# A change to a kernel

A Trainium2 kernel in Tile for eight cores. Each change is traced through the code before it is run; then its result is given, and at the end why.

## The inputs

From the reference program:

~~~python
D_MODEL = 1024
BATCH = 1
SEQ = 1024
DEPTH = 1
CHUNK = 64
HEAD_DIM = 64
RWKV_WIDTH = D_MODEL // 2
RWKV_HEADS = RWKV_WIDTH // HEAD_DIM
SC_WIDTH = D_MODEL // 4
SC_KERNEL = 3
CF_WIDTH = D_MODEL // 4
CF_KERNEL = 31
MIX_WIDTH = RWKV_WIDTH + SC_WIDTH + CF_WIDTH
IN_WIDTH = 3 * RWKV_WIDTH + 3 * SC_WIDTH + 2 * CF_WIDTH
DECAY_RANK = 64
ICLR_RANK = 64
GATE_RANK = 128
FFN_HIDDEN = ((8 * D_MODEL + 3 * 256 - 1) // (3 * 256)) * 256
NORM_EPS = 1e-6
LN_EPS = 1e-5
GN_EPS = 64e-5
kernel_name = "hymba_rwkv7_shortconv_conformer_trunk"
_drawn_inputs = setup_float32
def setup_float32(seed: int = 0) -> dict:
    key = jax.random.key(0)
    ks = iter(jax.random.split(key, 40))
    nrm = lambda shape, s: jax.random.normal(next(ks), shape, jnp.float32) * s
    unif = lambda shape: jax.random.uniform(next(ks), shape, jnp.float32)
    L = DEPTH
    return {
        "x": nrm((BATCH, SEQ, D_MODEL), 1.0),
        "w_in": nrm((L, D_MODEL, IN_WIDTH), D_MODEL ** -0.5),
        "mu_rkv": unif((L, 3 * RWKV_WIDTH)),
        "mu_wag": unif((L, 3, D_MODEL)),
        "w0": nrm((L, RWKV_WIDTH), 0.5),
        "w1": nrm((L, D_MODEL, DECAY_RANK), D_MODEL ** -0.5),
        "w2": nrm((L, DECAY_RANK, RWKV_WIDTH), 0.5 * DECAY_RANK ** -0.5),
        "a0": nrm((L, RWKV_WIDTH), 0.5),
        "a1": nrm((L, D_MODEL, ICLR_RANK), D_MODEL ** -0.5),
        "a2": nrm((L, ICLR_RANK, RWKV_WIDTH), 0.5 * ICLR_RANK ** -0.5),
        "g1": nrm((L, D_MODEL, GATE_RANK), D_MODEL ** -0.5),
        "g2": nrm((L, GATE_RANK, RWKV_WIDTH), GATE_RANK ** -0.5),
        "k_k": 0.85 + nrm((L, RWKV_WIDTH), 0.05),
        "k_a": 1.0 + nrm((L, RWKV_WIDTH), 0.05),
        "r_k": nrm((L, RWKV_HEADS, HEAD_DIM), 0.1),
        "lnx_g": 1.0 + nrm((L, RWKV_WIDTH), 0.05),
        "lnx_b": nrm((L, RWKV_WIDTH), 0.01),
        "sc_conv_w": nrm((L, SC_KERNEL, SC_WIDTH), SC_KERNEL ** -0.5),
        "cf_conv_w": nrm((L, CF_KERNEL, CF_WIDTH), CF_KERNEL ** -0.5),
        "cf_conv_b": nrm((L, CF_WIDTH), 0.01),
        "cf_ln_g": 1.0 + nrm((L, CF_WIDTH), 0.05),
        "cf_ln_b": nrm((L, CF_WIDTH), 0.01),
        "w_o": nrm((L, MIX_WIDTH, D_MODEL), MIX_WIDTH ** -0.5),
        "w_gate": nrm((L, D_MODEL, FFN_HIDDEN), D_MODEL ** -0.5),
        "w_up": nrm((L, D_MODEL, FFN_HIDDEN), D_MODEL ** -0.5),
        "w_down": nrm((L, FFN_HIDDEN, D_MODEL), FFN_HIDDEN ** -0.5),
        "pre_mix_g": 1.0 + nrm((L, D_MODEL), 0.05),
        "post_mix_g": 1.0 + nrm((L, D_MODEL), 0.05),
        "pre_ffn_g": 1.0 + nrm((L, D_MODEL), 0.05),
        "post_ffn_g": 1.0 + nrm((L, D_MODEL), 0.05),
    }
def setup_float32(seed=0):
    import zlib
    import numpy as np
    out = dict(_drawn_inputs(seed))
    spreads = {}
    factors = {'k_k': 64.0,
     'lnx_b': 21.553,
     'cf_conv_b': 7.924,
     'cf_ln_g': 2.705,
     'cf_ln_b': 22.234,
     'w1': 3.142,
     'w2': 3.128,
     'k_a': 3.255,
     'lnx_g': 4.107}
    for name, (base, spread) in spreads.items():
        noise = np.random.default_rng([zlib.crc32(name.encode()), seed]).standard_normal(out[name].shape)
        drawn = base * np.exp(spread * noise) if base else spread * noise
        out[name] = __import__('jax').numpy.asarray(drawn.astype(out[name].dtype))
    for name, factor in factors.items():
        out[name] = (out[name] * factor).astype(out[name].dtype)
    return out
def setup_inputs():
    return {k: jnp.asarray(v).astype(jnp.bfloat16) for k, v in setup_float32(0).items()}
~~~

## The kernel

This version passes the check below. Parts that the changes do not touch are left out, as marked.

~~~python
import numpy as np
import ml_dtypes
from concourse import mybir
from concourse.libnrt import PhysicalAddress, get_dma_mask_from_physical
from concourse.libnrt_rust import logical_to_physical_core_id
import concourse.bass as bass
AF = mybir.ActivationFunctionType
ALU = mybir.AluOpType
BF = mybir.dt.bfloat16
F32 = mybir.dt.float32
AX = mybir.AxisListType
G8 = [list(range(8))]
# ... lines 13 to 26 left out
def const_table():
    s = np.arange(128)[:, None]
    t = np.arange(128)[None, :]
    cols = {}
    cols["idn"] = (s == t)
    lo = (s <= 63).astype(np.float32)
    cols["tin"] = -((s <= t).astype(np.float32) - lo)
    cols["tex"] = -((s < t).astype(np.float32) - lo)
    b16 = (s // 16) == (t // 16)
# ... lines 36 to 44 stand in the diff
    e = np.zeros((128, 64))
    e[np.arange(128), np.arange(128) % 64] = 1
    cols["eye"] = e
    for bs in (16, 32, 64):
        odd = [c for c in range(128) if (c // bs) % 2 == 1]
        m = ((s // bs) % 2 == 0) & ((t // bs) == (s // bs) + 1)
        cols["mz%d" % bs] = m[:, odd]
    cols["hl"] = -np.concatenate([1 - lo, lo], axis=1)
    off, out, o = {}, [], 0
    for k, v in cols.items():
        v = np.broadcast_to(np.asarray(v, dtype=np.float32), (128, np.asarray(v).shape[1]))
        off[k] = (o, o + v.shape[1])
        o += v.shape[1]
        out.append(v)
    return np.concatenate(out, axis=1).astype(ml_dtypes.bfloat16), off
def kernel(tc, ins, outs):
    nc = tc.nc
    V, S, PE, PL, SP = nc.vector, nc.scalar, nc.tensor, nc.gpsimd, nc.sync
    pid = SP.partition_id()
    tab, off = const_table()
# ... lines 65 to 69 left out
    pers = tc.alloc_tile_pool(name="pers", bufs=1)
    rw = tc.alloc_tile_pool(name="rw", bufs=1)
    early = tc.alloc_tile_pool(name="early", bufs=1, side="right")
    conv = tc.alloc_tile_pool(name="conv", bufs=1, side="right")
    ps = tc.alloc_tile_pool(name="ps", bufs=6, space=bass.MemoryType.PSUM)
    ps2 = tc.alloc_tile_pool(name="ps2", bufs=2, space=bass.MemoryType.PSUM)
    def T(pool, shape, dt, name, **k):
        return pool.tile(shape, dt, name=name, **k)
    def bank(name):
        return ps.tile([128, 512], F32, name=name, tag="b")
    def bank2(name):
        return ps2.tile([128, 512], F32, name=name, tag="cp")
    def bankb(name):
        return ps.tile([128, 1024], BF, name=name, tag="b")
    S.preload_act_table_set("natural_log_exp_and_others")
    ct = T(pers, [128, tab.shape[1]], BF, "ct")
    def cst(n):
        a, b = off[n]
        return ct[:, a:b]
# ... lines 89 to 93 left out
    r1 = T(early, [128, 128], BF, "r1")
# ... lines 95 to 101 left out
    PL.dma_start(out=r1[32:40, :], in_=ins["pre_ffn_g"][0].rearrange("(a p) -> a p", p=128))
    PL.dma_start(out=r1[40:46, :], in_=ins["sc_conv_w"][0].rearrange("k (a p) -> (k a) p", p=128))
    PL.dma_start(out=r1[46:108, :], in_=ins["cf_conv_w"][0].rearrange("k (a p) -> (k a) p", p=128))
    PL.dma_start(out=r1[108:110, :], in_=ins["cf_conv_b"][0].rearrange("(a p) -> a p", p=128))
    PL.dma_start(out=r1[110:112, :], in_=ins["cf_ln_g"][0].rearrange("(a p) -> a p", p=128))
    PL.dma_start(out=r1[112:114, :], in_=ins["cf_ln_b"][0].rearrange("(a p) -> a p", p=128))
    xt = []
    for i in range(8):
        t_ = early.tile([128, 1024], BF, name="xt%d" % i)
# ... lines 111 to 117 left out
    wwa = T(early, [128, 8, 128], BF, "wwa")
    SP.dma_start(out=wwa[:, :, 0:64], in_=ins["w1"][0].rearrange("(a p) n -> p a n", p=128))
    SP.dma_start(out=wwa[:, :, 64:128], in_=ins["a1"][0].rearrange("(a p) n -> p a n", p=128))
    wg1 = T(early, [128, 8, 128], BF, "wg1")
# ... lines 122 to 124 left out
        src = ins[n][0] if n == "r_k" else ins[n][0].unsqueeze(0)
        PL.dma_start(out=r2[3 + j:4 + j, 0:64], in_=src)
# ... lines 127 to 138 left out
    wo = T(pers, [128, 8, 1024], BF, "wo")
# ... lines 140 to 142 left out
        l_ = [SP.dma_start(out=wo[:, b, :],
                           in_=ins["w_o"][0][0:512, :].rearrange("(R b p) n -> b R p n", b=4, p=16)[b]) for b in range(4)]
# ... lines 145 to 147 left out
        l_.append(SP.dma_start(out=gpo[:], in_=ins["post_mix_g"][0].partition_broadcast(128)))
        l_.append(SP.dma_start(out=gpf[:], in_=ins["post_ffn_g"][0].partition_broadcast(128)))
# ... lines 150 to 157 left out
        t_ = T(pers, [128, 1], F32, name)
# ... lines 159 to 164 left out
    idn = cst("idn")
    pT = T(pers, [128, 128], F32, "pT")
    pTb = T(pers, [128, 32], BF, "pTb")
    def sigmoid(dst, src, shape, name, bias=0.0, pool=rw, scale=-1.0):
        e_ = T(pool, shape, F32, name + "_e")
        S.activation(out=e_[:], in_=src, func=AF.Exp, scale=scale, bias=bias)
        S.activation(out=e_[:], in_=e_[:], func=AF.Ln, bias=1.0)
        S.activation(out=dst, in_=e_[:], func=AF.Exp, scale=-1.0)
# ... lines 173 to 179 left out
    dg = T(conv, [128, 68, 128], BF, "dg")
# ... lines 181 to 183 left out
    wwa1 = T(early, [128, 8, 128], BF, "wwa1")
    wg11 = T(early, [128, 8, 128], BF, "wg11")
    rkv = [T(rw, [128, 4, 128], BF, n) for n in ("r_eo", "k_eo", "v_eo")]
    gpre = pTb[:, 24:32]
    ET = mybir.EngineType
# ... lines 189 to 191 left out
        S.activation(out=rsx[:, i:i + 2], in_=ssx[:, i:i + 2], func=AF.Ln, scale=1.0 / 1024, bias=eps_rms)
        S.activation(out=rsx[:, i:i + 2], in_=rsx[:, i:i + 2], func=AF.Exp, scale=-0.5)
    def norm_scale(i):
        for k in (i, i + 1):
            V.tensor_scalar(out=xt[k][:], in0=xt[k][:], scalar1=rsx[:, k:k + 1], scalar2=None, op0=ALU.mult)
    def tr_pair(i):
        bs_ = []
        for k in (i, i + 1):
            b_ = bankb("trx%d" % k)
# ... lines 201 to 204 left out
    def evac_pair(bs_):
        for k, b_ in bs_:
            V.tensor_copy(out=hT[:, :, 1 + k * 128:1 + (k + 1) * 128], in_=b_[:].rearrange("p (a t) -> p a t", a=8))
    def proj_mm(q, h):
        b_ = bank("pj%d%d" % (q, h))
        for a in range(8):
            for p in range(2):
                rhs = hT[:, a, h * 512 + p * 128:h * 512 + p * 128 + 512].rearrange("p (c t) -> p c t", t=256)[:, :, 0:129]
                PE.matmul(b_[p * 64:(p + 1) * 64, 0:258].rearrange("p (c t) -> p c t", t=129),
                          lhsT=wrkv[:, a, q * 64:(q + 1) * 64], rhs=rhs, start=(a == 0), stop=(a == 7))
        return b_
    def proj_ev(q, h, b_):
        pm = rw.tile([128, 2, 129], BF, name="pm", tag="pm", bufs=2)
        src = b_[:, 0:258].rearrange("p (c t) -> p c t", t=129)
        S.activation(out=pm[:], in_=src, func=AF.Copy, scale=mu_q[q])
# ... lines 220 to 226 stand in the diff
        S.activation(out=junk[0:32, :], in_=xh[:], func=AF.Square, accum_out=sso[0:32, 1:2])
        S.activation(out=rso[:], in_=sso[:], func=AF.Ln, scale=1.0 / 1024, bias=eps_rms)
        S.activation(out=rso[:], in_=rso[:], func=AF.Exp, scale=-0.5)
        b0 = bankb("pr0")
        PE.transpose(b0[:, 0:32], r1[0:32, :], idn[0:32, 0:32])
        V.tensor_copy(out=pTb[:], in_=b0[:, 0:32])
        V.tensor_tensor(out=rso[0:32, 1:2], in0=rso[0:32, 1:2], in1=flag[:], op=ALU.mult)
        V.tensor_scalar(out=xno[:], in0=xo[:], scalar1=rso[:, 0:1], scalar2=None, op0=ALU.mult)
        V.tensor_scalar(out=xnh[:], in0=xh[:], scalar1=rso[0:32, 1:2], scalar2=None, op0=ALU.mult)
# ... lines 236 to 239 left out
        bh = bankb("trh")
        for a in range(8):
            PE.transpose(bh[:, a * 32:(a + 1) * 32], xnh[:, a * 128:(a + 1) * 128], idn[0:32, 0:32])
        norm_scale(0)
        V.tensor_tensor(out=hTo[:, :, 32:160], in0=bo[:].rearrange("p (a t) -> p a t", a=8),
                        in1=gpre.unsqueeze(2).to_broadcast([128, 8, 128]), op=ALU.mult)
        V.tensor_tensor(out=hTo[:, :, 0:32], in0=bh[:, 0:256].rearrange("p (a t) -> p a t", a=8),
# ... lines 247 to 252 stand in the diff
        t2 = tr_pair(2)
        norm_sq(4)
        PL.tensor_tensor(out=wrkv[:], in0=wrkv[:], in1=PL_scaled, op=ALU.mult)
        norm_scale(4)
# ... lines 257 to 273 stand in the diff
        b_ = bankb("pr2")
        PE.transpose(b_[:, 0:16], r2[:], idn[0:16, 0:16])
        V.tensor_copy(out=p2[:], in_=b_[:, 0:16])
        mu_q = [p2[:, i:i + 1] for i in range(3)]
        a0_, kk_, ka_, rk_, lg_, lb_ = [p2[:, i:i + 1] for i in (4, 5, 6, 7, 8, 9)]
        p3 = T(rw, [128, 8], F32, "p3")
        for i in range(3):
            V.tensor_scalar(out=p3[:, i:i + 1], in0=mu_q[i], scalar1=-1.0, scalar2=1.0, op0=ALU.mult, op1=ALU.add)
        V.tensor_scalar(out=p3[:, 3:4], in0=a0_, scalar1=-1.0, scalar2=None, op0=ALU.mult)
        V.tensor_scalar(out=p3[:, 4:5], in0=kk_, scalar1=-1.0, scalar2=None, op0=ALU.mult)
# ... lines 284 to 289 stand in the diff
        pk0 = proj_mm(1, 0)
        lh = bank("lh")
        for j, (wA, wB) in enumerate(((wwa, wwa1), (wg1, wg11))):
            o_ = lh[:, j * 128:(j + 1) * 128]
            for a in range(8):
                PE.matmul(o_, lhsT=wA[:, a, :], rhs=hTo[:, a, 32:160], start=(a == 0), stop=False)
# ... lines 296 to 302 left out
    V.tensor_scalar(out=lsend[0:64, 0, :], in0=tw[:], scalar1=2.0, scalar2=-1.0, op0=ALU.mult, op1=ALU.add)
    V.tensor_copy(out=lsend[64:128, 0, :], in_=lh[64:128, 0:128])
    sigmoid(lsend[:, 1, :], lh[:, 128:256], [128, 128], "tg", pool=early)
    with tc.collective(replica_groups=G8, shared_outs=[lall[:]], sems=1) as cc:
        (recv,) = cc.sems
        inc = cc.remote_dma_broadcast_einops(lall[:].rearrange("p r j c -> p r (j c)"),
# ... lines 309 to 315 stand in the diff
        after(d_, trig)
    proj_ev(1, 0, pk0)
    for q, h in ((2, 1), (1, 1), (0, 0), (0, 1)):
        proj_ev(q, h, proj_mm(q, h))
    Zfs = {}
    for bs in (16, 32, 64):
        Zfs[bs] = T(rw, [128, 8, 128], BF, "Zf%d" % bs)
        PL.memset(Zfs[bs][:], 0.0)
    r_, k_, v_ = [t_[:].rearrange("p i t -> p (i t)") for t_ in rkv]
    def EO(name, dt=BF):
        t_ = T(rw, [128, 512], dt, name)
        return t_
# ... lines 328 to 333 left out
    S.activation(out=ze[:], in_=zb[:], func=AF.Exp, scale=-1.0)
    S.activation(out=ze[:], in_=ze[:], func=AF.Ln, bias=1.0)
    S.activation(out=sg[:].rearrange("p c j -> p (c j)"), in_=ze[:], func=AF.Exp, scale=-1.0, bias=mhalf)
# ... lines 337 to 342 left out
    for c in range(8):
        p, i = c % 2, c // 2
        o_ = dnp[p * 64:(p + 1) * 64, i:i + 1]
        if c > 0:
            PE.matmul(o_, lhsT=sg[:, c - 1, :], rhs=hl[:, 0:1], start=True, stop=False)
        PE.matmul(o_, lhsT=sg[:, c, :], rhs=hl[:, 1:2], start=(c == 0), stop=True)
    E1, E2, E3 = EO("E1"), EO("E2"), EO("E3")
    S.activation(out=E1[:], in_=cin[:], func=AF.Exp)
    S.activation(out=E2[:], in_=cin[:], func=AF.Exp, scale=-1.0)
    S.activation(out=E3[:], in_=cex[:], func=AF.Exp)
    Dn = T(rw, [128, 4], F32, "Dn")
    S.activation(out=Dn[:], in_=dnp[:, 0:4], func=AF.Exp)
    def lora2(rhs_j, w_, name):
        b2 = bank(name)
# ... lines 357 to 364 left out
    gg = EO("gg")
    S.copy(out=gg[:], in_=gb[:])
    sq = EO("sq")
    S.activation(out=sq[:], in_=k_, func=AF.Square, scale=kk_)
# ... lines 369 to 371 left out
    S.activation(out=ri[:], in_=ssk[:], func=AF.Ln)
    S.activation(out=ri[:], in_=ri[:], func=AF.Exp, scale=-0.5)
    tk = EO("tk")
    V.scalar_tensor_tensor(out=tk[:], in0=ri[:], scalar=1e12, in1=k_, op0=ALU.min, op1=ALU.mult)
    AR = T(rw, [128, 4, 256], BF, "AR")
    def eo3(t_):
        return t_.rearrange("p (i t) -> p i t", i=4)
    V.scalar_tensor_tensor(out=AR[:, :, 0:128], in0=eo3(tk[:]), scalar=nkk, in1=eo3(E3[:]), op0=ALU.mult, op1=ALU.mult)
    aE2 = EO("aE2")
    V.tensor_tensor(out=aE2[:], in0=aa[:], in1=E2[:], op=ALU.mult)
    Bt = EO("Bt")
    V.scalar_tensor_tensor(out=Bt[:], in0=tk[:], scalar=kk_, in1=aE2[:], op0=ALU.mult, op1=ALU.mult)
    k2 = EO("k2")
    V.tensor_scalar(out=k2[:], in0=aa[:], scalar1=ka_, scalar2=omka, op0=ALU.mult, op1=ALU.add)
    V.tensor_tensor(out=k2[:], in0=k2[:], in1=k_, op=ALU.mult)
    Kt = EO("Kt")
    V.tensor_tensor(out=Kt[:], in0=k2[:], in1=E2[:], op=ALU.mult)
    V.tensor_tensor(out=AR[:, :, 128:256], in0=eo3(r_), in1=eo3(E1[:]), op=ALU.mult)
    def to_tok(src3, name):
        b2 = bankb("tt" + name)
        for i in range(4):
            PE.transpose(b2[:, i * 128:(i + 1) * 128], src3[:, i, :], idn)
        return b2
    vt = T(rw, [128, 8, 64], BF, "vt")
    b_ = to_tok(rkv[2][:], "v")
    vsum = T(rw, [128, 8], F32, "vsum")
    b3 = b_[:, 0:512].rearrange("p (c j) -> p c j", j=64)
# ... lines 399 to 459 stand in the diff
            for a in range(8):
                PE.matmul(b2[:, cb_ * 160:(cb_ + 1) * 160], lhsT=wsc[:, a, i * 256 + cb_ * 128:i * 256 + cb_ * 128 + 128],
                          rhs=hTo[:, a, :], start=(a == 0), stop=(a == 7))
# ... lines 463 to 468 left out
    V.tensor_tensor(out=uc[:], in0=val, in1=sgc[:], op=ALU.mult)
    ub = proj(2)
    us = T(conv, [128, 2, 160], BF, "us")
    S.copy(out=us[:], in_=ub)
    gc = proj(1)
    V.tensor_tensor(out=us[:], in0=gc, in1=us[:], op=ALU.mult)
    gbp = proj(0)
    gbs = T(conv, [128, 2, 128], BF, "gbs")
    S.copy(out=gbs[:], in_=gbp[:, :, 32:160])
    scT = T(pers, [128, 2, 128], BF, "scT")
    cfT = T(pers, [128, 2, 128], BF, "cfT")
    b2 = bank2("cvs")
# ... lines 481 to 484 left out
    V.tensor_tensor(out=scT[:], in0=b2[:, 0:256].rearrange("p (c t) -> p c t", c=2), in1=gbs[:], op=ALU.mult)
    b2 = bank2("cvc")
# ... lines 487 to 492 left out
        S.activation(out=cu[:, cb_, :], in_=b2[:, cb_ * 128:(cb_ + 1) * 128], func=AF.Identity, bias=pT[:, 108 + cb_:109 + cb_])
    b2 = bank2("cmean")
# ... lines 495 to 497 left out
    V.tensor_tensor(out=xc[:], in0=cu[:], in1=b2[:, 0:128].unsqueeze(1).to_broadcast([128, 2, 128]), op=ALU.subtract)
    xq = T(conv, [128, 2, 128], BF, "xq")
    S.activation(out=xq[:], in_=xc[:], func=AF.Square)
    b2 = bank2("cvar")
# ... lines 502 to 504 left out
    S.activation(out=rc[:], in_=b2[:, 0:128], func=AF.Ln, bias=eps_ln)
    S.activation(out=rc[:], in_=rc[:], func=AF.Exp, scale=-0.5)
    V.tensor_tensor(out=xc[:], in0=xc[:], in1=rc[:].unsqueeze(1).to_broadcast([128, 2, 128]), op=ALU.mult)
    for cb_ in range(2):
        V.tensor_scalar(out=xc[:, cb_, :], in0=xc[:, cb_, :], scalar1=pT[:, 110 + cb_:111 + cb_],
                        scalar2=pT[:, 112 + cb_:113 + cb_], op0=ALU.mult, op1=ALU.add)
    sl = T(conv, [128, 2, 128], F32, "sl")
    sigmoid(sl[:], xc[:], [128, 2, 128], "sl", pool=conv)
    V.tensor_tensor(out=cfT[:], in0=xc[:], in1=sl[:], op=ALU.mult)
    conv.release()
    early.release()
    gup = tc.alloc_tile_pool(name="gup", bufs=1, side="right", reuse_waits="tile")
    og = [T(gup, [128, 8, 512], BF, "og%d" % n) for n in range(2)]
    wgt, wup = [None] * 6, [None] * 6
    for i in range(5, -1, -1):
        for nm, lst in (("w_up", wup), ("w_gate", wgt)):
            lst[i] = gup.tile([128, 8, HB[i][1] - HB[i][0]], BF, name="%s%d" % (nm, i))
    def load_gu(i):
        a, b = HB[i]
        return [SP.dma_start(out=lst[i][:], in_=ins[nm][0][:, a:b].rearrange("(a p) n -> p a n", p=128))
# ... lines 525 to 550 stand in the diff
            o_ = b2[:, c * 16:(c + 1) * 16]
            PE.matmul(o_, lhsT=l_[:, c, :], rhs=s16 if src is None else src[:, c, :], start=True, stop=(add is None))
# ... lines 553 to 596 stand in the diff
            b3 = bank("du%d%d" % (bs, h))
            for i in range(4):
                c = 4 * h + i
                o_ = b3[:, i * 64:(i + 1) * 64].rearrange("p (b j) -> p b j", j=bs)
                PE.matmul(o_, lhsT=Tm[:, c, :], rhs=Zv[:, c], start=True, stop=False)
                PE.matmul(o_, lhsT=idn, rhs=Uo[:, c, :, 1, :], start=False, stop=True)
            S.copy(out=Uo[:, cs, :, 1, :], in_=b3[:, 0:256].rearrange("p (c b j) -> p c b j", b=nb, j=bs))
        if bs < 64:
            for h in range(2):
                cs = slice(4 * h, 4 * h + 4)
                b4 = bank("dt%d%d" % (bs, h))
                for i in range(4):
                    c = 4 * h + i
# ... lines 610 to 719 stand in the diff
    for i, (a, b) in enumerate(HB):
        nb = (b - a) // 128
        t_ = late.tile([128, nb, 1024], BF, name="wdn%d" % i)
        d_ = SP.dma_start(out=t_[:], in_=ins["w_down"][0][a:b, :].rearrange("(a p) n -> p a n", p=128))
        after(d_, trig)
        wdn.append(t_)
    def rms_tail(banks, nm):
# ... lines 727 to 751 left out
    for n in range(2):
        b_ = bank("trh2%d" % n)
        for a in range(4):
            PE.matmul(b_[:, a * 128:(a + 1) * 128], lhsT=x1b[:, n, a * 128:(a + 1) * 128], rhs=dgr[:], start=True, stop=True)
        if n == 0:
            V.tensor_tensor(out=h2T[:, 0:4, :], in0=b_[:].rearrange("p (a t) -> p a t", a=4),
                            in1=gpre2[:, 0:4].unsqueeze(2).to_broadcast([128, 4, 128]), op=ALU.mult)
        else:
# ... lines 760 to 765 stand in the diff
        nb = (b - a) // 128
        gbk, ubk = bank("fg%d" % i), bank("fu%d" % i)
        for wt, bk in ((wgt[i], gbk), (wup[i], ubk)):
            for m in range(nb):
                for kb in range(8):
                    PE.matmul(bk[:, m * 128:(m + 1) * 128], lhsT=wt[:, kb, m * 128:(m + 1) * 128], rhs=h2T[:, kb, :],
                              start=(kb == 0), stop=(kb == 7))
        sf = late.tile([128, 512], F32, name="sf", tag="sf", bufs=2)
        S.activation(out=sf[:, 0:nb * 128], in_=gbk[:, 0:nb * 128], func=AF.Silu)
        V.tensor_tensor(out=fT[:, 4 * i:4 * i + nb, :], in0=ubk[:, 0:nb * 128].rearrange("p (m t) -> p m t", t=128),
                        in1=sf[:, 0:nb * 128].rearrange("p (m t) -> p m t", t=128), op=ALU.mult)
        for n in range(2):
# ... lines 778 to 785 stand in the diff
    for n in range(2):
        S.activation(out=fjk[:, n, :], in_=fo[n][:], func=AF.Square, accum_out=fss[:, n:n + 1])
    V.scalar_tensor_tensor(out=frs[:], in0=fss[:, 0:1], scalar=1024e-6, in1=fss[:, 1:2], op0=ALU.add, op1=ALU.add)
# ... lines 789 to 798 stand in the diff
            dst = PhysicalAddress.from_phys(logical_to_physical_core_id(arm.logical - me, arm.node_id_4), node_id=arm.node_id_4)
            if me == 0:
                for n in range(2):
                    tot = 0
                    for r in range(1, 8):
                        src = logical_to_physical_core_id(arm.logical + r, arm.node_id_4)
                        tot += bin(get_dma_mask_from_physical(src, dst.phys)).count("1")
                    cc.wait_entry_barrier(synchronizes=[])
                    cc.wait_inc(cc.sems[n], tot, acquire=[og[n][:]])
            else:
                mask = get_dma_mask_from_physical(arm.pa.phys, dst.phys)
                for n in range(2):
                    cc.remote_dma(og[n][:, me, :], ob[:, n, :], remote_sem=cc.sems[n], pid=dst.pnc, routing_id=dst.rid,
# ... lines 812 to 817 left out
~~~

## The check

Each version is built for the chip and then run in the instruction-level simulator with its race detector on. The run must end, and the outputs must be finite and agree with the reference within bounds. A version can fail by a data race, a semaphore race, a deadlock, NaN or inf, wrong values, a read of memory that it has not written, or a refusal by the build. The simulator fills memory that was never written with NaN and refuses most reads of bytes that still belong to an earlier tile. Tile gives a tile its slot at its first write; tiles of one tag take their slots in the order in which the code first writes them, while other ready work may be reordered; a deadlock over slots is found when the kernel is built.

## Change 1, to the kernel above

~~~diff
--- before.py
+++ after.py
@@ -36,9 +36,9 @@
     cols["e16"] = (s < t) & b16
     cols["d16"] = (s > t) & b16
     cols["su"] = s < t
+    cols["iu"] = s <= t
     cols["b16"] = b16
     cols["s16"] = ((s % 16) == t)[:, 0:16]
-    cols["iu"] = s <= t
     cols["blk"] = (s // 64) == (t // 64)
     cols["one"] = np.ones((128, 128))
     cols["mean"] = np.full((128, 128), 1.0 / 256)
@@ -220,7 +220,7 @@
         V.scalar_tensor_tensor(out=rkv[q][:, 2 * h:2 * h + 2, :], in0=src[:, :, 1:129], scalar=omu[q],
                                in1=pm[:, :, 0:128], op0=ALU.mult, op1=ALU.add)
     PL_scaled = gpre.unsqueeze(2).to_broadcast([128, 8, 192])
-    with tc.manual_schedule(engines={ET.PE, ET.DVE}):
+    with tc.manual_schedule(engines={ET.PE, ET.DVE, ET.Activation}):
         V.memset(sso[:], 1.0)
         V.memset(hT[:, :, 0:1], 0.0)
         S.activation(out=junk[:], in_=xo[:], func=AF.Square, accum_out=sso[:, 0:1])
@@ -247,6 +247,9 @@
                         in1=gpre.unsqueeze(2).to_broadcast([128, 8, 32]), op=ALU.mult)
         norm_sq(2)
         t0 = tr_pair(0)
+        b1 = bankb("pr1")
+        PE.transpose(b1[:, 0:128], r1[:], idn)
+        V.tensor_copy(out=pT[:], in_=b1[:, 0:128])
         PL.tensor_tensor(out=dhT[:], in0=hTo[:, :, 31:159], in1=hTo[:, :, 32:160], op=ALU.subtract)
         norm_scale(2)
         evac_pair(t0)
@@ -257,17 +260,6 @@
         evac_pair(t2)
         t4 = tr_pair(4)
         norm_sq(6)
-        evac_pair(t4[0:1])
-        for q, (w_, o_) in enumerate(((wwa[:, :, 0:64], wwa1[:, :, 0:64]), (wwa[:, :, 64:128], wwa1[:, :, 64:128]),
-                                      (wg1[:], wg11[:]))):
-            n = 128 if q == 2 else 64
-            mu = pTb[:, q * 8:(q + 1) * 8].unsqueeze(2).to_broadcast([128, 8, n])
-            (PL if q == 2 else V).tensor_tensor(out=o_, in0=w_, in1=mu, op=ALU.mult)
-        norm_scale(6)
-        evac_pair(t4[1:2])
-        b1 = bankb("pr1")
-        PE.transpose(b1[:, 0:128], r1[:], idn)
-        V.tensor_copy(out=pT[:], in_=b1[:, 0:128])
         V.tensor_copy(out=r2[:, 64:128], in_=r2[:, 0:64])
         msend = T(rw, [64, 8, 128], BF, "msend")
         p2 = T(rw, [128, 16], F32, "p2")
@@ -284,6 +276,14 @@
         V.tensor_scalar(out=p3[:, 5:6], in0=ka_, scalar1=-1.0, scalar2=1.0, op0=ALU.mult, op1=ALU.add)
         omu = [p3[:, i:i + 1] for i in range(3)]
         na0, nkk, omka = p3[:, 3:4], p3[:, 4:5], p3[:, 5:6]
+        evac_pair(t4[0:1])
+        for q, (w_, o_) in enumerate(((wwa[:, :, 0:64], wwa1[:, :, 0:64]), (wwa[:, :, 64:128], wwa1[:, :, 64:128]),
+                                      (wg1[:], wg11[:]))):
+            n = 128 if q == 2 else 64
+            mu = pTb[:, q * 8:(q + 1) * 8].unsqueeze(2).to_broadcast([128, 8, n])
+            (PL if q == 2 else V).tensor_tensor(out=o_, in0=w_, in1=mu, op=ALU.mult)
+        norm_scale(6)
+        evac_pair(t4[1:2])
         pv0 = proj_mm(2, 0)
         t6 = tr_pair(6)
         evac_pair(t6)
@@ -309,7 +309,7 @@
                                              lsend[:].rearrange("p j c -> p (j c)"),
                                              remote_sem=recv, repeat="R p c -> S p R c")
         cc.wait_inc(recv, inc, acquire=[lall[:]])
-        trig = cc.last_trigger.ins.name
+        trig = trig_l = cc.last_trigger.ins.name
     def after(d_, name):
         tc.add_manual_dep(d_.ins, name, mybir.DependencyInfo(mybir.DependencyClass.Sync, mybir.DependencyReason.DATA))
     for d_ in [load_wsc(i) for i in (2, 1, 0)] + load_wo():
@@ -399,61 +399,11 @@
     V.tensor_reduce(out=vsum[:], in_=b3, axis=AX.X, op=ALU.add)
     V.tensor_scalar(out=vsum[:], in0=vsum[:], scalar1=1.0 / 64, scalar2=None, op0=ALU.mult)
     V.tensor_tensor(out=vt[:], in0=b3, in1=vsum[:].unsqueeze(2).to_broadcast([128, 8, 64]), op=ALU.subtract)
-    Lm = T(rw, [128, 8, 128], BF, "Lm")
-    D1 = T(rw, [128, 8, 128], BF, "D1")
-    E1m = T(rw, [128, 8, 128], BF, "E1m")
-    ArbT = T(rw, [128, 8, 128], BF, "ArbT")
-    AakT = T(rw, [128, 8, 128], BF, "AakT")
-    ArkT = T(rw, [128, 8, 128], BF, "ArkT")
-    def par4(t_, p, i0=0, i1=4):
-        return t_[:].rearrange("p (i q) t -> p q i t", q=2)[:, p, i0:i1]
-    def cb(n, k):
-        a = cst(n)
-        return a.unsqueeze(1).to_broadcast([128, k, a.shape[1]])
-    for p in range(2):
-        rows = slice(p * 64, (p + 1) * 64)
-        b2 = bank("g3%d" % p)
-        for i in range(4):
-            PE.matmul(b2[:, i * 128:(i + 1) * 128], lhsT=AR[rows, i, 0:128], rhs=eo3(Bt[:])[rows, i, :], start=True, stop=True)
-        b23 = b2[:].rearrange("p (i t) -> p i t", i=4)
-        S.copy(out=par4(Lm, p), in_=b23)
-        V.tensor_tensor(out=par4(D1, p), in0=b23, in1=cb("d16", 4), op=ALU.mult)
-    for p in range(2):
-        rows = slice(p * 64, (p + 1) * 64)
-        for h in range(2):
-            b2 = bank("g1%d%d" % (p, h))
-            for i in range(2):
-                PE.matmul(b2[:, i * 256:(i + 1) * 256], lhsT=eo3(Bt[:])[rows, 2 * h + i, :], rhs=AR[rows, 2 * h + i, :], start=True, stop=True)
-            b23 = b2[:].rearrange("p (i t) -> p i t", i=2)
-            V.tensor_tensor(out=par4(E1m, p, 2 * h, 2 * h + 2), in0=b23[:, :, 0:128], in1=cb("e16", 2), op=ALU.mult)
-            o_ = par4(ArbT, p, 2 * h, 2 * h + 2)
-            S.copy(out=o_, in_=b23[:, :, 128:256])
-            PL.tensor_tensor(out=o_, in0=o_, in1=cb("iu", 2), op=ALU.mult)
-    def fill_g2(p, h):
-        rows = slice(p * 64, (p + 1) * 64)
-        b2 = bank("g2%d%d" % (p, h))
-        for i in range(2):
-            PE.matmul(b2[:, i * 256:(i + 1) * 256], lhsT=eo3(Kt[:])[rows, 2 * h + i, :], rhs=AR[rows, 2 * h + i, :], start=True, stop=True)
-        b23 = b2[:].rearrange("p (i t) -> p i t", i=2)
-        o_ = par4(AakT, p, 2 * h, 2 * h + 2)
-        o2 = par4(ArkT, p, 2 * h, 2 * h + 2)
-        S.copy(out=o_, in_=b23[:, :, 0:128])
-        V.tensor_copy(out=o2, in_=b23[:, :, 128:256])
-        PL.tensor_tensor(out=o_, in0=o_, in1=cb("su", 2), op=ALU.mult)
-        PL.tensor_tensor(out=o2, in0=o2, in1=cb("iu", 2), op=ALU.mult)
-    Rt = T(rw, [128, 8, 128], BF, "Rt")
-    Btok = T(rw, [128, 8, 64], BF, "Btok")
-    Ktok = T(rw, [128, 8, 64], BF, "Ktok")
-    def fill_tok(src, dst, name):
-        b_ = to_tok(src, name)
-        V.tensor_copy(out=dst, in_=b_[:, 0:512].rearrange("p (c j) -> p c j", j=64))
-    def fill_akv():
-        b_ = bank("akv")
-        for c in range(8):
-            PE.matmul(b_[:, c * 64:(c + 1) * 64], lhsT=AakT[:, c, :], rhs=vt[:, c, :], start=True, stop=True)
-        S.copy(out=Rt[:, :, 64:128], in_=b_[:].rearrange("p (c j) -> p c j", j=64))
     for j in range(68):
-        (PL if j % 3 == 0 else V).tensor_scalar(out=dg[:, j, :], in0=idn, scalar1=pT[:, 40 + j:41 + j], scalar2=1.0, op0=ALU.mult, op1=ALU.mult)
+        on_pool = j % 3 == 0
+        d_ = (PL if on_pool else V).tensor_scalar(out=dg[:, j, :], in0=idn, scalar1=pT[:, 40 + j:41 + j], scalar2=1.0, op0=ALU.mult, op1=ALU.mult)
+        if on_pool:
+            tc.add_manual_dep(d_.ins, trig_l, mybir.DependencyInfo(mybir.DependencyClass.NoSync, mybir.DependencyReason.DATA))
     def proj(i):
         b2 = bank2("sc%d" % i)
         for cb_ in range(2):
@@ -525,26 +475,49 @@
                 for nm, lst in (("w_gate", wgt), ("w_up", wup))]
     for i in range(4):
         load_gu(i)
-    U2 = T(rw, [128, 8, 128], BF, "U2")
+    Lm = T(rw, [128, 8, 128], BF, "Lm")
+    D1 = T(rw, [128, 8, 128], BF, "D1")
+    E1m = T(rw, [128, 8, 128], BF, "E1m")
+    ArbT = T(rw, [128, 8, 128], BF, "ArbT")
+    AKT = T(rw, [128, 8, 2, 128], BF, "AKT")
+    Rt = T(rw, [128, 8, 128], BF, "Rt")
+    Btok = T(rw, [128, 8, 64], BF, "Btok")
+    Ktok = T(rw, [128, 8, 64], BF, "Ktok")
+    U = T(rw, [128, 8, 128], BF, "U")
     Tm = T(rw, [128, 8, 128], BF, "Tm")
     D2 = T(rw, [128, 8, 128], BF, "D2")
     E2m = T(rw, [128, 8, 128], BF, "E2m")
-    def level(dst, prods, nm, add=None):
+    D4 = D1
+    Ucs = [T(rw, [128, 8, 16], BF, "Uc%d" % i) for i in range(5)]
+    W = T(rw, [128, 8, 128], BF, "W")
+    MT = T(rw, [128, 4, 64], BF, "MT")
+    ND = T(rw, [128, 4, 64], F32, "ND")
+    RW = T(rw, [128, 4, 128], BF, "RW")
+    rk2, BG, G2 = EO("rk2"), EO("BG"), EO("G2")
+    q = T(rw, [128, 4, 64], BF, "q")
+    mrecv = T(pers, [128, 4, 128], BF, "mrecv")
+    ssy = T(rw, [128, 8], F32, "ssy")
+    rsy = T(rw, [128, 8], F32, "rsy")
+    ysq = T(rw, [128, 512], BF, "ysq")
+    yn = T(rw, [128, 512], BF, "yn")
+    ym = T(rw, [128, 512], BF, "ym")
+    s16 = cst("s16")
+    b16 = cst("b16").rearrange("p (b j) -> p b j", j=16).unsqueeze(1)
+    suiu = ct[:, off["su"][0]:off["iu"][1]]
+    def par4(t_, p, i0=0, i1=4):
+        return t_.rearrange("p (i q) t -> p q i t", q=2)[:, p, i0:i1]
+    def cb(n, k):
+        a = cst(n)
+        return a.unsqueeze(1).to_broadcast([128, k, a.shape[1]])
+    def level(dst, prods, nm):
         for h in range(2):
             b2 = bank(nm + str(h))
             for i in range(4):
                 c = 4 * h + i
-                o_ = b2[:, i * 128:(i + 1) * 128]
-                PE.matmul(o_, lhsT=prods[0][:, c, :], rhs=prods[1][:, c, :], start=True, stop=(add is None))
-                if add is not None:
-                    l_, r__ = add(c)
-                    PE.matmul(o_, lhsT=l_, rhs=r__, start=False, stop=True)
+                PE.matmul(b2[:, i * 128:(i + 1) * 128], lhsT=prods[0][:, c, :], rhs=prods[1][:, c, :], start=True, stop=True)
             src = b2[:].rearrange("p (i t) -> p i t", i=4)
             V.tensor_copy(out=dst[:, 4 * h:4 * h + 2, :], in_=src[:, 0:2])
             S.copy(out=dst[:, 4 * h + 2:4 * h + 4, :], in_=src[:, 2:4])
-    D4 = D1
-    Ucs = [T(rw, [128, 8, 16], BF, "Uc%d" % i) for i in range(5)]
-    s16 = cst("s16")
     def clevel(dst, l_, src, nm, add):
         b2 = bank(nm)
         for c in range(8):
@@ -553,44 +526,88 @@
             if add is not None:
                 PE.matmul(o_, lhsT=idn, rhs=s16 if add is True else add[:, c, :], start=False, stop=True)
         S.copy(out=dst[:], in_=b2[:, 0:128].rearrange("p (c j) -> p c j", j=16))
+    def fill_g2(p, h):
+        rows = slice(p * 64, (p + 1) * 64)
+        b2 = bank("g2%d%d" % (p, h))
+        for i in range(2):
+            PE.matmul(b2[:, i * 256:(i + 1) * 256], lhsT=eo3(Kt[:])[rows, 2 * h + i, :], rhs=AR[rows, 2 * h + i, :], start=True, stop=True)
+        o_ = par4(AKT[:].rearrange("p c k t -> p c (k t)"), p, 2 * h, 2 * h + 2)
+        S.copy(out=o_, in_=b2[:].rearrange("p (i t) -> p i t", i=2))
+        PL.tensor_tensor(out=o_, in0=o_, in1=suiu.unsqueeze(1).to_broadcast([128, 2, 256]), op=ALU.mult)
+    def fill_tok(src, dst, name):
+        b_ = to_tok(src, name)
+        V.tensor_copy(out=dst, in_=b_[:, 0:512].rearrange("p (c j) -> p c j", j=64))
+    mixp = [bank2("mix0"), bank2("mix1")]
+    def mix_part(j0, n):
+        for j in range(j0, j0 + 4):
+            kb = (4, 5, 6, 7, 0, 1, 2, 3)[j]
+            lhs = scT[:, kb - 4, :] if kb in (4, 5) else cfT[:, kb - 6, :] if kb in (6, 7) else mrecv[:, kb, :]
+            PE.matmul(mixp[n][:], lhsT=lhs, rhs=wo[:, kb, n * 512:(n + 1) * 512], start=(j == 0), stop=(j == 7))
+    def warm(n, name):
+        wb = bank(name)
+        for _ in range(n):
+            PE.matmul(wb[:], lhsT=idn, rhs=ct[:, 0:512], start=True, stop=True)
+    man = tc.manual_schedule(engines={ET.PE, ET.DVE, ET.Activation})
+    man.__enter__()
+    for p in (1, 0):
+        rows = slice(p * 64, (p + 1) * 64)
+        b2 = bank("g3%d" % p)
+        for i in range(4):
+            PE.matmul(b2[:, i * 128:(i + 1) * 128], lhsT=AR[rows, i, 0:128], rhs=eo3(Bt[:])[rows, i, :], start=True, stop=True)
+        b23 = b2[:].rearrange("p (i t) -> p i t", i=4)
+        S.copy(out=par4(Lm[:], p), in_=b23)
+        if p == 0:
+            V.tensor_tensor(out=par4(D1[:], p), in0=b23, in1=cb("d16", 4), op=ALU.mult)
+        else:
+            PL.tensor_tensor(out=par4(D1[:], p), in0=par4(Lm[:], p), in1=cb("d16", 4), op=ALU.mult)
+    for p in range(2):
+        rows = slice(p * 64, (p + 1) * 64)
+        for h in range(2):
+            b2 = bank("g1%d%d" % (p, h))
+            for i in range(2):
+                PE.matmul(b2[:, i * 256:(i + 1) * 256], lhsT=eo3(Bt[:])[rows, 2 * h + i, :], rhs=AR[rows, 2 * h + i, :], start=True, stop=True)
+            b23 = b2[:].rearrange("p (i t) -> p i t", i=2)
+            V.tensor_tensor(out=par4(E1m[:], p, 2 * h, 2 * h + 2), in0=b23[:, :, 0:128], in1=cb("e16", 2), op=ALU.mult)
+            o_ = par4(ArbT[:], p, 2 * h, 2 * h + 2)
+            S.copy(out=o_, in_=b23[:, :, 128:256])
+            PL.tensor_tensor(out=o_, in0=o_, in1=cb("iu", 2), op=ALU.mult)
+    V.scalar_tensor_tensor(out=rk2[:], in0=r_, scalar=rk_, in1=k2[:], op0=ALU.mult, op1=ALU.mult)
     level(D2, (E1m, D1), "d2")
     level(E2m, (D1, E1m), "e2")
     clevel(Ucs[0], D1, None, "uc1", True)
+    bon = bank("bon")
+    PE.matmul(bon[:], lhsT=cst("blk"), rhs=rk2[:], start=True, stop=True)
     level(D4, (E2m, D2), "d4")
     clevel(Ucs[1], D2, Ucs[0], "uc2", Ucs[0])
-    fill_g2(0, 0)
+    V.tensor_tensor(out=BG[:], in0=bon[:], in1=v_, op=ALU.mult)
+    V.scalar_tensor_tensor(out=BG[:], in0=BG[:], scalar=lb_, in1=gg[:], op0=ALU.add, op1=ALU.mult)
+    V.tensor_scalar(out=G2[:], in0=gg[:], scalar1=lg_, scalar2=None, op0=ALU.mult)
     clevel(Ucs[2], D4, Ucs[1], "uc4", Ucs[1])
     clevel(Ucs[3], D4, Ucs[2], "uc5", None)
-    fill_g2(0, 1)
     clevel(Ucs[4], D4, Ucs[3], "uc8", Ucs[2])
-    U = U2
-    b16 = cst("b16").rearrange("p (b j) -> p b j", j=16).unsqueeze(1)
     for h in range(4):
         cs = slice(2 * h, 2 * h + 2)
         (PL if h == 3 else V).tensor_tensor(out=U[:, cs].rearrange("p c (b j) -> p c b j", j=16), in1=b16.to_broadcast([128, 2, 8, 16]),
                                             in0=Ucs[4][:, cs].unsqueeze(2).to_broadcast([128, 2, 8, 16]), op=ALU.mult)
-    b2 = bankb("t8")
-    for c in range(8):
-        PE.transpose(b2[:, c * 128:(c + 1) * 128], U[:, c, :], idn)
-    src = b2[:].rearrange("p (c t) -> p c t", c=8)
-    S.copy(out=Tm[:, 0:4], in_=src[:, 0:4])
-    S.copy(out=Tm[:, 4:8], in_=src[:, 4:8])
-    fill_g2(1, 0)
-    fill_g2(1, 1)
-    fill_tok(AR[:, :, 0:128], Rt[:, :, 0:64], "a")
+    fill_g2(0, 0)
+    b8 = [bankb("t8%d" % h) for h in range(2)]
+    for h in range(2):
+        for i in range(4):
+            PE.transpose(b8[h][:, i * 128:(i + 1) * 128], U[:, 4 * h + i, :], idn)
+        S.copy(out=Tm[:, 4 * h:4 * h + 4], in_=b8[h][:, 0:512].rearrange("p (c t) -> p c t", c=4))
     for bs in (16, 32, 64):
         nb = 64 // bs
         Zf = Zfs[bs]
         Zv = Zf[:].rearrange("p c (b q j) -> p c b q j", q=2, j=bs)[:, :, :, 1, :]
         Uo = U[:].rearrange("p c (b q j) -> p c b q j", q=2, j=bs)
         To = Tm[:].rearrange("p c (b q j) -> p c b q j", q=2, j=bs)
+        mz = cst("mz%d" % bs).rearrange("p (b j) -> p b j", j=bs).unsqueeze(1).to_broadcast([128, 4, nb, bs])
         for h in range(2):
             cs = slice(4 * h, 4 * h + 4)
             b2 = bank("z%d%d" % (bs, h))
             for i in range(4):
                 PE.matmul(b2[:, i * 64:(i + 1) * 64].rearrange("p (b j) -> p b j", j=bs), lhsT=Lm[:, 4 * h + i, :],
                           rhs=Uo[:, 4 * h + i, :, 1, :], start=True, stop=True)
-            mz = cst("mz%d" % bs).rearrange("p (b j) -> p b j", j=bs).unsqueeze(1).to_broadcast([128, 4, nb, bs])
             V.tensor_tensor(out=Zv[:, cs], in0=b2[:, 0:256].rearrange("p (c b j) -> p c b j", b=nb, j=bs), in1=mz, op=ALU.mult)
         for h in range(2):
             cs = slice(4 * h, 4 * h + 4)
@@ -610,110 +627,125 @@
                     o_ = b4[:, i * 64:(i + 1) * 64].rearrange("p (b j) -> p b j", j=bs)
                     PE.matmul(o_, lhsT=Zf[:, c, :], rhs=To[:, c, :, 0, :], start=True, stop=False)
                     PE.matmul(o_, lhsT=idn, rhs=To[:, c, :, 0, :], start=False, stop=True)
-                S.copy(out=To[:, cs, :, 0, :], in_=b4[:, 0:256].rearrange("p (c b j) -> p c b j", b=nb, j=bs))
+                V.tensor_copy(out=To[:, cs, :, 0, :], in_=b4[:, 0:256].rearrange("p (c b j) -> p c b j", b=nb, j=bs))
         if bs == 16:
+            fill_g2(0, 1)
+            fill_g2(1, 0)
             fill_tok(eo3(Bt[:]), Btok[:], "b")
-            fill_akv()
         if bs == 32:
+            fill_g2(1, 1)
+            fill_tok(AR[:, :, 0:128], Rt[:, :, 0:64], "a")
             fill_tok(eo3(Kt[:]), Ktok[:], "k")
-    rk2 = EO("rk2")
-    V.scalar_tensor_tensor(out=rk2[:], in0=r_, scalar=rk_, in1=k2[:], op0=ALU.mult, op1=ALU.mult)
-    bon = bank("bon")
-    PE.matmul(bon[:], lhsT=cst("blk"), rhs=rk2[:], start=True, stop=True)
-    BG = EO("BG")
-    V.tensor_tensor(out=BG[:], in0=bon[:], in1=v_, op=ALU.mult)
-    V.scalar_tensor_tensor(out=BG[:], in0=BG[:], scalar=lb_, in1=gg[:], op0=ALU.add, op1=ALU.mult)
-    G2 = EO("G2")
-    V.tensor_scalar(out=G2[:], in0=gg[:], scalar1=lg_, scalar2=None, op0=ALU.mult)
-    W = T(rw, [128, 8, 128], BF, "W")
+    b_ = bank("akv")
+    for c in range(8):
+        PE.matmul(b_[:, c * 64:(c + 1) * 64], lhsT=AKT[:, c, 0, :], rhs=vt[:, c, :], start=True, stop=True)
+    V.tensor_copy(out=Rt[:, :, 64:128], in_=b_[:].rearrange("p (c j) -> p c j", j=64))
     level(W, (U, Rt), "w")
     mtb, nbk, rwb = bank("mtb"), bank("nbk"), bank("rwb")
     for c in range(8):
         p, i = c % 2, c // 2
         PE.matmul(mtb[p * 64:(p + 1) * 64, i * 64:(i + 1) * 64], lhsT=W[:, c, 0:64], rhs=Btok[:, c, :], start=True, stop=True)
-    for c in range(7):
-        p, i = (c + 1) % 2, (c + 1) // 2
-        o_ = nbk[p * 64:(p + 1) * 64, i * 64:(i + 1) * 64]
-        PE.matmul(o_, lhsT=Btok[:, c, :], rhs=W[:, c, 64:128], start=True, stop=False)
-        PE.matmul(o_, lhsT=Ktok[:, c, :], rhs=vt[:, c, :], start=False, stop=True)
+        if c < 7:
+            p, i = (c + 1) % 2, (c + 1) // 2
+            o_ = nbk[p * 64:(p + 1) * 64, i * 64:(i + 1) * 64]
+            PE.matmul(o_, lhsT=Btok[:, c, :], rhs=W[:, c, 64:128], start=True, stop=False)
+            PE.matmul(o_, lhsT=Ktok[:, c, :], rhs=vt[:, c, :], start=False, stop=True)
     for c in range(8):
         p, i = c % 2, c // 2
         PE.matmul(rwb[p * 64:(p + 1) * 64, i * 128:(i + 1) * 128], lhsT=W[:, c, 0:64], rhs=ArbT[:, c, :], start=True, stop=True)
-    MT = T(rw, [128, 4, 64], BF, "MT")
-    V.tensor_tensor(out=MT[:], in0=mtb[:, 0:256].rearrange("p (i j) -> p i j", j=64), in1=cb("eye", 4), op=ALU.add)
-    ND = T(rw, [128, 4, 64], F32, "ND")
     nb3 = nbk[:, 0:256].rearrange("p (i j) -> p i j", j=64)
     V.tensor_tensor(out=ND[64:128], in0=nb3[64:128], in1=Dn[64:128].unsqueeze(2).to_broadcast([64, 4, 64]), op=ALU.mult)
+    V.tensor_copy(out=q[64:128, 0, :], in_=ND[64:128, 0, :])
+    V.tensor_tensor(out=MT[:], in0=mtb[:, 0:256].rearrange("p (i j) -> p i j", j=64), in1=cb("eye", 4), op=ALU.add)
     V.tensor_tensor(out=ND[0:64, 1:4], in0=nb3[0:64, 1:4], in1=Dn[0:64, 1:4].unsqueeze(2).to_broadcast([64, 3, 64]), op=ALU.mult)
-    RW = T(rw, [128, 4, 128], BF, "RW")
-    mixp = [bank2("mix0"), bank2("mix1")]
-    def mix_part(j0, n):
-        for j in range(j0, j0 + 4):
-            kb = (4, 5, 6, 7, 0, 1, 2, 3)[j]
-            lhs = scT[:, kb - 4, :] if kb in (4, 5) else cfT[:, kb - 6, :] if kb in (6, 7) else mrecv[:, kb, :]
-            PE.matmul(mixp[n][:], lhsT=lhs, rhs=wo[:, kb, n * 512:(n + 1) * 512], start=(j == 0), stop=(j == 7))
-    mix_part(0, 0)
-    mix_part(0, 1)
-    q = T(rw, [128, 4, 64], BF, "q")
-    mrecv = T(pers, [128, 4, 128], BF, "mrecv")
-    ssy = T(rw, [128, 8], F32, "ssy")
-    rsy = T(rw, [128, 8], F32, "rsy")
-    ysq = T(rw, [128, 512], BF, "ysq")
-    yn = T(rw, [128, 512], BF, "yn")
-    ym = T(rw, [128, 512], BF, "ym")
-    V.tensor_copy(out=q[64:128, 0, :], in_=ND[64:128, 0, :])
-    for h in range(2):
-        V.tensor_tensor(out=RW[:, 2 * h:2 * h + 2], in0=rwb[:].rearrange("p (i t) -> p i t", i=4)[:, 2 * h:2 * h + 2],
-                        in1=AR[:, 2 * h:2 * h + 2, 128:256], op=ALU.add)
-    for h in range(2):
-        ybs = [bank("yb%d%d" % (h, p)) for p in range(2)]
-        for i in (2 * h, 2 * h + 1):
-            for p in range(2):
-                c = 2 * i + p
-                rows = slice(p * 64, (p + 1) * 64)
-                if 0 < c < 7:
-                    cp = bank("cp")
-                    np_, ni = (c + 1) % 2, (c + 1) // 2
-                    nrows = slice(np_ * 64, (np_ + 1) * 64)
-                    PE.matmul(cp[nrows, 0:64], lhsT=MT[rows, i, :], rhs=q[rows, i, :], start=True, stop=True)
-                    V.scalar_tensor_tensor(out=q[nrows, ni, :], in0=cp[nrows, 0:64], scalar=Dn[nrows, ni:ni + 1],
-                                           in1=ND[nrows, ni, :], op0=ALU.mult, op1=ALU.add)
-                o_ = ybs[p][:, (i % 2) * 64:(i % 2) * 64 + 64]
-                PE.matmul(o_, lhsT=ArbT[:, c, :], rhs=W[:, c, 64:128], start=True, stop=False)
-                PE.matmul(o_, lhsT=ArkT[:, c, :], rhs=vt[:, c, :], start=False, stop=(c == 0))
-                if c > 0:
-                    PE.matmul(o_, lhsT=RW[rows, i, :], rhs=q[rows, i, :], start=False, stop=True)
-        hs = slice(256 * h, 256 * h + 256)
+    def step(c):
+        p, i = c % 2, c // 2
+        rows = slice(p * 64, (p + 1) * 64)
+        cp = bank("cp")
+        np_, ni = (c + 1) % 2, (c + 1) // 2
+        nrows = slice(np_ * 64, (np_ + 1) * 64)
+        PE.matmul(cp[nrows, 0:64], lhsT=MT[rows, i, :], rhs=q[rows, i, :], start=True, stop=True)
+        V.scalar_tensor_tensor(out=q[nrows, ni, :], in0=cp[nrows, 0:64], scalar=Dn[nrows, ni:ni + 1],
+                               in1=ND[nrows, ni, :], op0=ALU.mult, op1=ALU.add)
+    def y_mm(c, ybs):
+        p, i = c % 2, c // 2
+        rows = slice(p * 64, (p + 1) * 64)
+        o_ = ybs[p][:, (i % 2) * 64:(i % 2) * 64 + 64]
+        PE.matmul(o_, lhsT=ArbT[:, c, :], rhs=W[:, c, 64:128], start=True, stop=False)
+        PE.matmul(o_, lhsT=AKT[:, c, 1, :], rhs=vt[:, c, :], start=False, stop=(c == 0))
+        if c > 0:
+            PE.matmul(o_, lhsT=RW[rows, i, :], rhs=q[rows, i, :], start=False, stop=True)
+    def half(t_, h, p):
+        return t_[:, 256 * h:256 * h + 256].rearrange("p (i q j) -> p q i j", q=2, j=64)[:, p]
+    def post1(h, ybs):
+        for p in range(2):
+            S.activation(out=half(ysq, h, p), in_=ybs[p][:, 0:128].rearrange("p (i j) -> p i j", j=64), func=AF.Square)
+    def post2(h):
         ss4, rs4 = ssy[:, 4 * h:4 * h + 4], rsy[:, 4 * h:4 * h + 4]
-        for p in range(2):
-            S.activation(out=ysq[:, hs].rearrange("p (i q j) -> p q i j", q=2, j=64)[:, p],
-                         in_=ybs[p][:, 0:128].rearrange("p (i j) -> p i j", j=64), func=AF.Square)
-        V.tensor_reduce(out=ss4, in_=ysq[:, hs].rearrange("p (c j) -> p c j", j=64), axis=AX.X, op=ALU.add)
+        V.tensor_reduce(out=ss4, in_=ysq[:, 256 * h:256 * h + 256].rearrange("p (c j) -> p c j", j=64), axis=AX.X, op=ALU.add)
         S.activation(out=rs4, in_=ss4, func=AF.Ln, scale=1.0 / 64, bias=eps_gn)
         S.activation(out=rs4, in_=rs4, func=AF.Exp, scale=-0.5)
+    def post3(h, ybs):
+        rs4 = rsy[:, 4 * h:4 * h + 4]
         for p in range(2):
-            V.tensor_tensor(out=yn[:, hs].rearrange("p (i q j) -> p q i j", q=2, j=64)[:, p],
-                            in0=ybs[p][:, 0:128].rearrange("p (i j) -> p i j", j=64),
+            V.tensor_tensor(out=half(yn, h, p), in0=ybs[p][:, 0:128].rearrange("p (i j) -> p i j", j=64),
                             in1=rs4.rearrange("p (i q) -> p q i", q=2)[:, p].unsqueeze(2).to_broadcast([128, 2, 64]), op=ALU.mult)
         b2 = bankb("yT%d" % h)
         for i in range(2):
             PE.transpose(b2[:, i * 128:(i + 1) * 128], yn[:, 256 * h + i * 128:256 * h + (i + 1) * 128], idn)
+        return b2
+    def post4(h, b2):
+        hs = slice(256 * h, 256 * h + 256)
         V.tensor_tensor(out=ym[:, hs], in0=b2[:, 0:256], in1=G2[:, hs], op=ALU.mult)
         for p in range(2):
             rows = slice(p * 64, (p + 1) * 64)
             o_ = msend[:].rearrange("p (i q) t -> p q i t", q=2)[:, p, 2 * h:2 * h + 2, :]
             V.tensor_tensor(out=o_, in0=eo3(ym[:])[rows, 2 * h:2 * h + 2, :], in1=eo3(BG[:])[rows, 2 * h:2 * h + 2, :], op=ALU.add)
+    yb0 = [bank("yb0%d" % p) for p in range(2)]
+    step(1)
+    for h in range(2):
+        V.tensor_tensor(out=RW[:, 2 * h:2 * h + 2], in0=rwb[:].rearrange("p (i t) -> p i t", i=4)[:, 2 * h:2 * h + 2],
+                        in1=AR[:, 2 * h:2 * h + 2, 128:256], op=ALU.add)
+    y_mm(0, yb0)
+    step(2)
+    y_mm(1, yb0)
+    step(3)
+    y_mm(2, yb0)
+    step(4)
+    y_mm(3, yb0)
+    post1(0, yb0)
+    step(5)
+    yb1 = [bank("yb1%d" % p) for p in range(2)]
+    y_mm(4, yb1)
+    step(6)
+    y_mm(5, yb1)
+    post2(0)
+    y_mm(6, yb1)
+    y_mm(7, yb1)
+    post1(1, yb1)
+    t0 = post3(0, yb0)
+    post2(1)
+    post4(0, t0)
+    mix_part(0, 0)
+    mix_part(0, 1)
+    t1 = post3(1, yb1)
+    post4(1, t1)
+    warm(5, "wm0")
     with tc.collective(replica_groups=G8, shared_outs=[mrecv[:]], sems=1) as cc:
         (recv,) = cc.sems
         inc = cc.remote_dma_broadcast_einops(mrecv[:], msend[:], remote_sem=recv,
                                              rearrange="R (b p) S c -> S (R p) b c", sizes=dict(b=4, p=16))
         cc.wait_inc(recv, inc, acquire=[mrecv[:]])
         trig = cc.last_trigger.ins.name
+    for n in range(2):
+        d_ = PL.memset(og[n][:], 0.0)
+        tc.add_manual_dep(d_.ins, trig, mybir.DependencyInfo(mybir.DependencyClass.NoSync, mybir.DependencyReason.DATA))
     for i in (4, 5):
         for d_ in load_gu(i):
             after(d_, trig)
     mix_part(4, 0)
     mix_part(4, 1)
+    warm(12, "wm1")
     rw.release()
     late = tc.alloc_tile_pool(name="late", bufs=1, reuse_waits="tile")
     wdn = []
@@ -760,6 +792,7 @@
             for a in range(4):
                 S.activation(out=h2T[:, 4 + a, :], in_=b_[:, a * 128:(a + 1) * 128], func=AF.Copy, scale=gpre2[:, 4 + a:5 + a])
     V.tensor_scalar(out=gpf[:], in0=gpf[:], scalar1=32.0, scalar2=None, op0=ALU.mult)
+    man.__exit__(None, None, None)
     fT = T(late, [128, 22, 128], BF, "fT")
     fo = [ps2.tile([128, 512], F32, name="fo%d" % n, tag="cp") for n in range(2)]
     for i, (a, b) in enumerate(HB):
@@ -778,8 +811,6 @@
             for m in range(nb):
                 kk = 4 * i + m
                 PE.matmul(fo[n][:], lhsT=fT[:, kk, :], rhs=wdn[i][:, m, n * 512:(n + 1) * 512], start=(kk == 0), stop=(kk == 21))
-    for n in range(2):
-        PL.memset(og[n][:], 0.0)
     fss = T(late, [128, 2], F32, "fss")
     frs = T(late, [128, 1], F32, "frs")
     fjk = T(late, [128, 2, 512], BF, "fjk")
@@ -789,10 +820,13 @@
     PL.tensor_tensor(out=frs[:], in0=frs[:], in1=mhalf, op=ALU.pow)
     rs = frs
     ob = T(late, [128, 2, 512], BF, "ob")
+    man = tc.manual_schedule(engines={ET.DVE})
+    man.__enter__()
     for n in range(2):
         V.scalar_tensor_tensor(out=tmf[:, n, :], in0=fo[n][:], scalar=rs[:, 0:1], in1=gpf[:, n * 512:(n + 1) * 512],
                                op0=ALU.mult, op1=ALU.mult)
         V.tensor_tensor(out=ob[:, n, :], in0=tmf[:, n, :], in1=x1[:, n, :], op=ALU.add)
+    man.__exit__(None, None, None)
     with tc.collective(replica_groups=G8, shared_outs=[og[0][:], og[1][:]], sems=2) as cc:
         for arm in tc.SwitchCoreId([mybir.EngineType.Pool], n=128):
             me = arm.logical % 8
~~~

### Trace

1. Hunks in order.
- Constants: column block "iu" moves to stand directly after "su".
- First manual block gains `ET.Activation`.
- `b1`/`pr1` to `pT` moves up, after `tr_pair(0)`; the `wwa1`/`wg11` scaling, `norm_scale(6)` and both `evac_pair(t4...)` move below `p3`.
- `trig_l` is added as a second name for the trigger.
- Lm/D1/E1m/ArbT/AakT/ArkT code leaves the place before conv; pool `dg` operations get a NoSync edge to `trig_l`.
- Tiles are declared after `load_gu`; AKT [128,8,2,128] replaces AakT and ArkT; U replaces U2; `level` loses `add`; a manual block on PE, DVE and Activation opens.
- `bon`, BG and G2 move up; `t8` becomes two banks; `dt` copies go to DVE; the fills are redistributed.
- The scan is split into `step`, `y_mm`, `post1` to `post4`; `warm` banks are added.
- `og` memsets move to after the second trigger.
- The manual block closes before fT; a DVE-only block surrounds the last outputs.

2. Does `suiu = ct[:, off["su"][0]:off["iu"][1]]` cover exactly two masks? Insertion order is now "su", "iu", "b16", so the offsets are adjacent and the width is 256: first s<t, then s<=t. Other users look up by name, so the shift of "b16" and "s16" is harmless to them.

3. First block, bank count of tag "b" (6 slots). Around `tr_pair(0)`, live tiles are at most pr0, bo, bh, trx0, trx1, pr1, which is 6. DVE order then reads pr0, bo, bh, pr1, then `evac_pair(t0)`, and none of those reads wait on a later PE write. Next are trx2 and trx3, evacuated before trx4 and trx5. With t4 still held, pr2 makes 3; it is read at once. After that come pv0, trx6, trx7, pk0 and lh, within 6.

4. Who writes before the moved reads? `pT` is read from r1, whose printed DMAs to rows 32 to 114 stand earlier; the remaining rows are left out, but the transpose of the full `r1[:]` is after all of that in either version. `mu` reads pTb, written just after pr0. `proj_mm(2, 0)` at h=0, p=1, c=1 reads hT columns 384 to 512, which is tokens up to 511, filled by t0 and t2. Moving t4 below p3 therefore loses nothing. `lh` reads wwa1 and wg11 after their scaling in code order.

5. Can Activation in code order close a cycle? Code order respects data flow: `norm_sq(6)` precedes `norm_scale(6)`, which precedes `tr_pair(6)`. Only slots could add backward edges, and step 3 found none. Lines 296 to 302 are left out.

6. The `dg` edges: 23 of 68 (j=0,3,...,66) wait in order behind the first trigger. The trigger depends on lsend, which comes from lh, tw and tg; none reads dg. Consumers of dg are conv matmuls, later. No cycle. pT is ready before.

7. AKT indexing. `fill_g2(p,h)` writes b2 columns i*256 with Kt against AR[.., 0:256]: the first 128 are the Aak product, the next 128 Ark. `par4(AKT[:].rearrange("p c k t -> p c (k t)"), p, 2h, 2h+2)` has shape [128,2,256], and the copy source with i=2 is [128,2,256]. The mask is s<t on k=0 and s<=t on k=1. For p=1, h=1, i=0 the chunk is c=2*2+1=5. `akv` reads k=0 and `y_mm` reads k=1, as AakT and ArkT did. The Pool multiply has SBUF operands only, so the rule that GpSimd cannot access PSUM is kept.

8. D1 with p=1: `PL.tensor_tensor(out=par4(D1[:], p), in0=par4(Lm[:], p), ...)` reads bf16 Lm, written by `S.copy` just before, instead of PSUM. The mask is 0 or 1, so the rounding matches a direct bf16 write. Legal, and Lm stays unmasked for the `z` products.

9. Are all fills done before use? (0,0) after U; (0,1), (1,0) and Btok at bs=16; (1,1), Rt[0:64] and Ktok at bs=32. `akv` then fills Rt[64:128], and `level(W, (U, Rt))` comes after. `mtb` needs Btok and W; `nbk` needs Ktok. All present. The aliased `D4 = D1` is written after `d2`, `e2` and `uc1` read D1, which tracked write-after-read covers.

10. The scan. q[64:128,0] is copied from ND, then MT. `step(1)`: rows 64:128, i=0, output cp[0:64], writes q[0:64,1]; ND[0:64,1] was written on DVE just before. `step(2)` reads q[0:64,1] and writes q[64:128,1]. `step(6)`: rows 0:64, i=3, writes q[64:128,3], and `y_mm(7)` reads that. Each `y_mm(c)` follows `step(c-1)`: y_mm(4) after step(3), y_mm(6) after step(5). `y_mm(0)` does not touch the unwritten q[0:64,0], since it stops at `stop=(c == 0)`. RW is written before y_mm(1).

11. PSUM accumulation. The Trainium skill's PSUM page warns that a `first_mm` clears the bits of the whole bank in the quadrants written. In yb banks each c opens and closes its group before the next opens (`y_mm` issues two or three matmuls in a row). In `nbk` the pair is also consecutive, and the interleaved `mtb` matmuls go to another bank. mix0 and mix1 stay open from j=0 to j=7, but each owns its bank; yT, wm0 and wm1 use tag "b", not "cp".

12. Is there a slot deadlock in the scan with PE and DVE fixed? mtb, nbk, rwb, then cp of step(1): 4. yb00 goes to a fifth; cp of step(2) is the sixth at most, while mtb and nbk are freed by MT and ND ahead of it on DVE, and rwb by RW. Then yb00, yb01 and one cp, later plus yb10 and yb11: 5. yT0 also fits, because the last cp is read by step(6). A strictly rotating slot choice would make yb10 (the sixth first write after yb00) wait on yb00, whose last read, post3, sits behind step(6) on DVE. Slots, however, come from a free pool, so any freed slot serves and that cycle does not form.

13. Remaining slots: bon with d40, d41 and uc2 makes 4. Warm tiles have only PE writers and are freed after them; their operands idn and ct[:, 0:512] are constants already loaded. mix0 and mix1 need the "cp" slots of cmean and cvar, whose readers are conv operations outside the block and earlier in code, so they drain.

14. `og` memset: the slot sits in gup, over conv and early memory, whose readers finish without needing the memset. The NoSync edge puts it behind the second trigger; that trigger needs msend, not og. Could a remote row arrive before the memset? The sends lie inside the last collective, which declares `shared_outs=[og[0][:], og[1][:]]`; the memset now stands further ahead of it in program order than it did.

15. Space: AKT is 4096 bytes, equal to AakT plus ArkT; U equals U2. Nothing else grows. The calls to `level` without `add` match its new signature, and `par4` always receives an AP. The tail block fixes only DVE order: stt, add, stt, add, with rs from Pool before it.

16. Weighing: masks, shapes, q order and bank groups all agree. The riskiest access is yb10's first write while yb00 is unread, closed by the free-pool choice among 6 slots, and next the earlier `og` memset, closed by the collective's declared shared outputs. The remaining doubt is how a collective behaves inside a manual block. The forecast is a pass.

Verdict before the run: it passes the check (chance of passing: 79 in 100).

### Result

The version passed the check.

## Why change 1 passed

A near version read memory that it had not written, or went out of bounds:

~~~text
concourse.bass_interp.WorkerFailure: Worker process crashed during simulation: 2 (exit code 1), 3 (exit code 1), 4 (exit code 1), 6 (exit code 1)
Worker 2 raised RuntimeError: Attempt to read data for sbuf tensor og0_935 (id: 101) accessed memory that's potentially conflicting with
- wsc_180 (line 77, id: 27)
(The other workers' errors are in this exception's `raised`, and on stderr.)
~~~

From that version to this one:

~~~diff
--- before.py
+++ after.py
@@ -738,4 +738,7 @@
         cc.wait_inc(recv, inc, acquire=[mrecv[:]])
         trig = cc.last_trigger.ins.name
+    for n in range(2):
+        d_ = PL.memset(og[n][:], 0.0)
+        tc.add_manual_dep(d_.ins, trig, mybir.DependencyInfo(mybir.DependencyClass.NoSync, mybir.DependencyReason.DATA))
     for i in (4, 5):
         for d_ in load_gu(i):
~~~

The change takes `PL.memset(og[n][:], 0.0)` away from its place before `fss` and puts it after the second collective's trigger. In the printed code this memset is the only local write that covers all of `og[0]` and `og[1]`. The remote DMAs fill `og[n][:, me, :]`, and only on the core with `me == 0`, from senders r = 1 to 7.

The near version has the memset in neither place. Its run stops on workers 2, 3, 4 and 6, and worker 2 reports a read of `og0_935` whose bytes may still belong to `wsc_180`. In the printed code a core whose `me` is not 0 has nothing else that takes the bytes over from the earlier tile; the messages of workers 3, 4 and 6 are not shown. The reader is likely the code after the arms, in left-out lines.

The rule comes from the message and the check's terms: most reads of bytes that still belong to an earlier tile are refused, and a tile gets its slot at its first write. The added memset is that write on every core. `shared_outs=[og[0][:], og[1][:]]` names the buffers in the later collective, which follows the memset in the code. The passing kernel before the change had the memset too, only later. The NoSync edge to `trig` concerns order; a version without it was not run.

On a chip. No chip run of this version is shown, and a pass in the simulator leaves that open.

The trace in hindsight. Step 14 came nearest to the deciding line, but it asked only about the slot's earlier readers, the trigger, and whether a remote row could arrive before the memset; it never asked who else writes `og`, which the near run answers. Recounted and right: 23 Pool `dg` operations, chunk 5, 4096 bytes for AKT, yb10 as the sixth first write after yb00.

The pass settles for this simulator the doubts about a collective inside the manual block and about yb10's slot. Step 3 rested on left-out lines for `bo`, step 5 on lines 296 to 302; step 14's account of the memory under `og` rested on the unseen `wsc` allocation, which the message bears out.

To carry over. When a memset of a buffer filled by remote writes is moved or removed, list on each core every local write that covers it before its first read, since a core that receives nothing has only that memset.
